# A change to a kernel

A Trainium2 kernel in raw Bass. Each change is traced through the code before it is run; then its result is given, and at the end why.

## The inputs

From the reference program:

~~~python
D_MODEL = 1024
BATCH = 1
SEQ = 512
DEPTH = 1
CONV_CH = D_MODEL
CONV_WIDTH = 31
HEAD_DIM = 64
N_Q_HEADS = D_MODEL // HEAD_DIM
N_KV_HEADS = N_Q_HEADS // 8
GROUP = N_Q_HEADS // N_KV_HEADS
WINDOW = 128
ROT_DIM = HEAD_DIM // 4
ROPE_THETA = 500000.0
W_CONV_COLS = 2 * CONV_CH
W_Q_COLS = N_Q_HEADS * HEAD_DIM
W_KV_COLS = N_KV_HEADS * HEAD_DIM
W_GATE_COLS = 2 * D_MODEL
IN_COLS = W_CONV_COLS + W_Q_COLS + 2 * W_KV_COLS + W_GATE_COLS
N_EXPERTS = 32
TOP_K = 4
D_EXPERT = D_MODEL
SWIGLU_LIMIT = 7.0
SWIGLU_ALPHA = 1.702
EXPERT_BLOCK = 128
RMS_EPS = 1e-5
LN_EPS = 1e-5
kernel_name = "hybrid_conformer_swa_sink_moe_block"
F32 = jnp.float32
_drawn_inputs = setup_inputs
def setup_inputs(seed: int = 0) -> dict:
    key = jax.random.key(seed)
    ks = jax.random.split(key, 20)
    L, D, C, E, F = DEPTH, D_MODEL, CONV_CH, N_EXPERTS, D_EXPERT
    nrm = lambda k, shape, fan: jax.random.normal(k, shape, F32) * (fan ** -0.5)
    x = jax.random.normal(ks[0], (BATCH, SEQ, D), F32)
    positions = jnp.broadcast_to(jnp.arange(SEQ, dtype=jnp.int32), (BATCH, SEQ))
    return {
        "x": x,
        "positions": positions,
        "g_mix_norm": 1.0 + 0.02 * jax.random.normal(ks[1], (L, D), F32),
        "w_in": nrm(ks[2], (L, D, IN_COLS), D),
        "w_dw": nrm(ks[3], (L, CONV_WIDTH, C), CONV_WIDTH),
        "b_dw": 0.01 * jax.random.normal(ks[4], (L, C), F32),
        "g_conv_ln": 1.0 + 0.02 * jax.random.normal(ks[5], (L, C), F32),
        "b_conv_ln": 0.01 * jax.random.normal(ks[6], (L, C), F32),
        "w_conv_out": nrm(ks[7], (L, C, D), C),
        "attn_sinks": 0.5 * jax.random.normal(ks[8], (L, N_Q_HEADS), F32),
        "w_attn_out": nrm(ks[9], (L, N_Q_HEADS * HEAD_DIM, D), N_Q_HEADS * HEAD_DIM),
        "w_out": nrm(ks[10], (L, D, D), D),
        "g_ffn_norm": 1.0 + 0.02 * jax.random.normal(ks[11], (L, D), F32),
        "w_router": nrm(ks[12], (L, D, E), D),
        "b_router": 0.01 * jax.random.normal(ks[13], (L, E), F32),
        "w_mlp1": nrm(ks[14], (L, E, D, 2 * F), D),
        "b_mlp1": 0.01 * jax.random.normal(ks[15], (L, E, 2 * F), F32),
        "w_mlp2": nrm(ks[16], (L, E, F, D), F),
        "b_mlp2": 0.01 * jax.random.normal(ks[17], (L, E, D), F32),
        "g_final": 1.0 + 0.02 * jax.random.normal(ks[18], (D,), F32),
    }
def setup_inputs(seed=0):
    import zlib
    import numpy as np
    out = dict(_drawn_inputs(seed))
    spreads = {}
    factors = {'b_conv_ln': 2.803, 'attn_sinks': 5.901, 'b_mlp1': 8.0, 'b_mlp2': 8.0, 'g_final': 2.906}
    for name, (base, spread) in spreads.items():
        noise = np.random.default_rng([zlib.crc32(name.encode()), seed]).standard_normal(out[name].shape)
        drawn = base * np.exp(spread * noise) if base else spread * noise
        out[name] = __import__('jax').numpy.asarray(drawn.astype(out[name].dtype))
    for name, factor in factors.items():
        out[name] = (out[name] * factor).astype(out[name].dtype)
    return out
~~~

## The kernel

This version passes the check below. Parts that the changes do not touch are left out, as marked.

~~~python
from contextlib import ExitStack
import numpy as np
import concourse.bass as bass
from concourse import mybir
F32 = mybir.dt.float32
F32R = mybir.dt.float32r
BF16 = mybir.dt.bfloat16
I32 = mybir.dt.int32
ALU = mybir.AluOpType
ACT = mybir.ActivationFunctionType
AX = mybir.AxisListType
P = 128
D = 1024
SEQ = 512
# ... lines 15 to 20 stand in the diff
KV = 2
HD = 64
WIN = 128
SCALE = HD ** -0.5
EPS = 1e-5
E = 32
TOPK = 4
CAP = 96
G = 32
NG = CAP // G
K_EACH = 4
PAIRS = KB // 2
FC = 256
LIMIT = 7.0
ALPHA = 1.702
# ... lines 36 to 51 stand in the diff
K_P = K_HALFPI + 1
K_E = K_P + 1
K_TILE = K_E + E
K_SEG = K_TILE + TT
K_W = K_SEG + P
B_TRI, B_ONE, B_SLOT = 0, 128, 256
HOT = NG * P + CAP
B_TOK = B_SLOT + HOT
B_W = B_TOK + TT * 3
V_DW, V_BDW, V_GLN, V_BLN, V_GMIX, V_BR = 0, 248, 256, 264, 272, 280
V_W = 281
TWO_PI = 2.0 * np.pi
PI_A = 6.28125
PI_B = float(np.floor((TWO_PI - PI_A) * 2**20) / 2**20)
# ... lines 66 to 72 stand in the diff
SKIPPED = 4096.0
class Tensors:
    pass
class Chain:
    def __init__(self, eng, sem):
        self.eng, self.sem, self.n = eng, sem, 0
    def add(self, ins):
        ins.then_inc(self.sem, 1)
        self.n += 1
    def sync(self, back=0, base=0):
        self.eng.wait_ge(self.sem, base + self.n - back)
    def link(self, ins, base=0):
        self.add(ins)
        self.sync(0, base)
def at(ap3, i):
    return ap3[:, bass.ds(i, 1), :].rearrange("p a n -> p (a n)")
# ... lines 89 to 92 left out
def rotated(t, j):
    return t.kT[:, j, WIN:] if j < KV else t.qT[:, j - KV, :]
def bias_part(x):
    return x % TT, x // TT, (0, 1, 2, 3, 6, 7, 0, 1)[x]
def gated_bias(pe, t, x):
    j, c, b = bias_part(x)
    pe.matmul(t.bank[b][:, :], t.gT[:, j, :], t.b2[:, c * SEQ:(c + 1) * SEQ], start=True, stop=True).then_inc(t.s_bias, 1)
# ... lines 100 to 102 left out
def dense_half(nc, t):
    bank = t.bank
    ident = t.kf[:, K_ID:K_ID + P]
    eps = t.eps[:, 0:1]
    with nc.Block() as block:
        @block.sync
        def _(sp):
# ... lines 110 to 115 left out
            with sp.Fori(1, C_KV // NSLOT) as r:
                for s in range(NSLOT):
                    sp.wait_ge(t.s_prod, (r - 1) * NSLOT + s + 1)
                    sp.dma_start(t.wring[:, s, :], t.d_dense[bass.ds(r * NSLOT + s, 1)].rearrange("a p n -> (a p) n")).then_inc(t.s_w[s], 16)
            for n in range(C_KV, C_GATE + NSLOT):
                if n != SKIP:
                    if n - NSLOT != SKIP:
                        sp.wait_ge(t.s_prod, used(n - NSLOT))
                    sp.dma_start(t.wring[:, n % NSLOT, :], t.d_dense[n]).then_inc(t.s_w[n % NSLOT], 16)
            with sp.Fori(C_GATE // NSLOT + 1, N_CHUNK // NSLOT) as r:
                for s in range(NSLOT):
                    sp.wait_ge(t.s_prod, (r - 1) * NSLOT + s)
                    sp.dma_start(t.wring[:, s, :], t.d_dense[bass.ds(r * NSLOT + s, 1)].rearrange("a p n -> (a p) n")).then_inc(t.s_w[s], 16)
            sp.wait_ge(t.s_prod, used(C_WOUT - 1))
# ... lines 130 to 135 left out
            sp.wait_ge(t.s_prod, used(N_CHUNK - 1))
# ... lines 137 to 141 left out
        @block.gpsimd
        def _(pool):
            pool.memset(t.cT[:, :, 0:HALO], 0.0).then_inc(t.s_zero, 1)
            pool.memset(t.kT[:, :, 0:WIN], 0.0).then_inc(t.s_zero, 1)
            pool.memset(t.v[:, 0, :], 0.0).then_inc(t.s_zero, 1)
            def weight_rest(slot, hi, count):
                pool.wait_ge(t.s_whi, count)
                pool.tensor_tensor(t.wlo[:, slot, :], t.wring[:, slot, :], hi.bitcast(F32), ALU.subtract).then_inc(t.s_wlo, 1)
            def rest(x, hi, lo, k, count):
                pool.wait_ge(t.s_hi, count)
                pool.tensor_tensor(lo[:, k, :], x[:, k, :], hi[:, k, :].bitcast(F32), ALU.subtract).then_inc(t.s_lo, 1)
            def add_rows(which, rows, k):
                if k > 1:
                    pool.wait_ge(t.s_csum, which * (KB - 1) + k - 1)
                total = t.csum[:, which, :]
                pool.tensor_tensor(total, rows[:, 0, :] if k == 1 else total, rows[:, k, :], ALU.add).then_inc(t.s_csum, 1)
            def add_conv(k):
                pool.wait_ge(t.s_conv, k + 1)
                add_rows(0, t.cv, k)
            for n in range(2):
# ... lines 162 to 177 stand in the diff
                i = n - C_GATE - I_MEAN - 1
                for j in range(2 * i, 2 * i + 2) if 0 <= i < 5 else ():
                    x = rotated(t, j)
                    if j == 0:
                        pool.wait_ge(t.s_evac, C_KV + KV)
                    if j >= 2:
# ... lines 184 to 191 stand in the diff
                weight_rest(n % NSLOT, upper(t, n), used(n))
                rest(t.mix, t.mix_hi, t.mix_lo, k, 2 * KB + k + 1)
            for n in range(C_WOUT + 2, N_CHUNK):
                weight_rest(n % NSLOT, upper(t, n), used(n))
        @block.scalar
        def _(act):
            act.dma_start(t.kb32[:, :], t.d_kb).then_inc(t.s_const, 16)
            act.dma_start(t.chan[:, :], t.d_chan).then_inc(t.s_const, 16)
# ... lines 200 to 202 left out
            def weight_upper(slot, hi, loaded):
                act.wait_ge(t.s_w[slot], loaded)
                act.activation(hi, t.wring[:, slot, :], ACT.Copy).then_inc(t.s_whi, 1)
            act.wait_ge(t.s_eps, 1)
            act.activation(t.nv1[:, 0:1], t.eps[:, 0:1], ACT.Sqrt).then_inc(t.s_root, 1)
# ... lines 208 to 210 left out
            for n in range(2):
                weight_upper(n, upper(t, n), 16)
            act.wait_ge(t.s_stat, 1)
            act.activation(t.rstd[:, :], bank[7][:, :], ACT.Sqrt, bias=eps).then_inc(t.s_root, 1)
            for k in range(KB):
                act.wait_ge(t.s_uT, k + 1)
                act.activation(t.u_hi[:, k, :], t.uT[:, k, :], ACT.Copy).then_inc(t.s_hi, 1)
# ... lines 218 to 252 stand in the diff
                for k in range(4 * (i - I_MEAN), 4 * (i - I_MEAN) + 4) if i in (I_MEAN, I_MEAN + 1) else ():
                    act.wait_ge(t.s_cent, k + 1)
                    act.activation(t.xT[:, k, :], t.cv[:, k, :], ACT.Square).then_inc(t.s_lnsq, 1)
                for k in range(4 * (i - I_VAR), 4 * (i - I_VAR) + 4) if i in (I_VAR, I_VAR + 1) else ():
                    act.wait_ge(t.s_lnt, k + 1)
                    act.activation(t.xT[:, k, :], t.cv[:, k, :], ACT.Sigmoid, bias=t.chan[:, V_BLN + k:V_BLN + k + 1],
                                   scale=t.chan[:, V_GLN + k:V_GLN + k + 1]).then_inc(t.s_lns, 1)
# ... lines 260 to 278 stand in the diff
                    act.wait_ge(t.s_pv, u)
                act.activation(t.pT[:, 0, :, :], halves(bank[4][:, :], P), ACT.Copy).then_inc(t.s_ept0, 1)
                act.wait_ge(t.s_pv, u + 1)
                act.activation(heads_of(t.o_hi, u), halves(bank[6][:, 0:2 * WIN], WIN), ACT.Copy).then_inc(t.s_eo, 1)
                if u + 2 < NU:
                    exponentials(u + 2)
                if u == 0:
                    weight_upper((C_COUT + 1) % NSLOT, upper(t, C_COUT + 1), 16 * loads(C_COUT + 1))
                elif u % 2 and u > 1:
                    n = C_COUT + (u + 1) // 2
                    act.wait_ge(t.s_prod, used(n - 2))
                    weight_upper(n % NSLOT, upper(t, n), 16 * loads(n))
            n = C_AOUT + 1
            act.wait_ge(t.s_prod, used(n - 2))
            weight_upper(n % NSLOT, upper(t, n), 16 * loads(n))
# ... lines 294 to 297 left out
            for n in range(C_AOUT + 2, N_CHUNK):
                act.wait_ge(t.s_prod, used(n - 2))
                weight_upper(n % NSLOT, upper(t, n), 16 * loads(n))
                k = n - C_AOUT - 2
                if k < KB:
                    act.wait_ge(t.s_merge, KB + k + 1)
                    act.activation(t.mix_hi[:, k, :], t.mix[:, k, :], ACT.Copy).then_inc(t.s_hi, 1)
            act.activation(t.nv1[:, 0:1], t.eps[:, 0:1], ACT.Sqrt).then_inc(t.s_root, 1)
            for j in range(TT):
# ... lines 307 to 309 left out
                act.activation(t.u2[:, j, :], t.h[:, j, :], ACT.Square, accum_out=t.ss[:, j:j + 1]).then_inc(t.s_ss, 1)
                act.wait_ge(t.s_ss, j + 1)
                act.activation(t.ss[:, j:j + 1], t.ss[:, j:j + 1], ACT.Sqrt, bias=eps, scale=1.0 / D).then_inc(t.s_root, 1)
            for j in range(TT):
                act.wait_ge(t.s_ut, 2 * j + 1)
                act.activation(t.u2T[:, 0:4, j * P:(j + 1) * P], halves(bank[2 * (j % 2)][:, :], P), ACT.Copy).then_inc(t.s_eut0, 1)
            act.wait_ge(t.s_top, 1)
            for j in range(TT):
                act.activation(t.gexp[:, j, :], t.logits[:, j, :], ACT.Exp, bias=t.nv1[:, j:j + 1]).then_inc(t.s_gexp, 1)
        @block.tensor
        def _(pe):
            def parts(out, lhs_hi, lhs_lo, rhs_hi, rhs_lo, start, stop):
                for i, (a, b) in enumerate(((lhs_hi, rhs_hi), (lhs_lo, rhs_hi), (lhs_hi, rhs_lo))):
                    mm = pe.matmul(out, a, b, start=start and i == 0, stop=stop and i == 2)
                return mm
            def product(out, s, hi, count, rhs_hi, rhs_lo, ks=range(KB), ready=False):
                pe.wait_ge(t.s_wlo, count)
                for k in ks:
                    if ready:
                        pe.wait_ge(t.s_lo, k + 1)
                    mm = parts(out, hi[:, k * P:(k + 1) * P], t.wlo[:, s, k * P:(k + 1) * P], rhs_hi[:, k, :], rhs_lo[:, k, :], k == 0, k == KB - 1)
                if KB - 1 in ks:
                    mm.then_inc(t.s_prod, 1)
# ... lines 333 to 339 stand in the diff
                    pe.wait_ge(t.s_masked, 2 * (u - 1))
                for x in range(2):
                    for half in range(2):
                        rows = slice(half * HD, half * HD + HD)
                        mm = pe.matmul(bank[2 * (u % 2) + half][:, x * 2 * WIN:(x + 1) * 2 * WIN], t.qT[rows, hp + x, blk * WIN:(blk + 1) * WIN],
                                       t.kT[rows, kv, blk * WIN:(blk + 2) * WIN], start=True, stop=True)
                mm.then_inc(t.s_score, 1)
# ... lines 347 to 351 left out
            for s in range(NSLOT):
                product(bank[s][:, :], s, upper(t, s), s + 1, t.u_hi, t.u_lo, ready=(s == 0))
            with pe.Fori(1, C_KV // NSLOT) as r:
                for s in range(NSLOT):
                    pe.wait_ge(t.s_evac, r * 4 + s - 3)
                    product(bank[s][:, :], s, upper(t, s), r * 4 + s + 1, t.u_hi, t.u_lo)
            for n in range(C_KV, SKIP):
                pe.wait_ge(t.s_evac, n - 3)
                product(bank[n % NSLOT][:, :], n % NSLOT, upper(t, n), used(n), t.u_hi, t.u_lo)
            for n in range(C_GATE, C_COUT):
                s, i = n % NSLOT, n - C_GATE
                if i == I_MEAN:
                    pe.wait_ge(t.s_csum, KB - 1)
                    pe.matmul(bank[6][:, :], t.kf[:, K_MEAN:K_MEAN + P], t.csum[:, 0, :], start=True, stop=True).then_inc(t.s_stat, 1)
                if i == I_VAR:
# ... lines 367 to 375 stand in the diff
                        mm = pe.transpose(bank[4][:, j * P:(j + 1) * P], t.vT[:, j * P:(j + 1) * P], ident)
                    mm.then_inc(t.s_vt, 1)
                if i >= I_MEAN:
                    for j in range(2 * (i - I_MEAN), min(2 * (i - I_MEAN) + 2, KB + KV)):
                        if j >= 2:
                            pe.wait_ge(t.s_rot, j - 1)
                        else:
                            pe.wait_ge(t.s_v, 1)
                        pe.matmul(bank[4 + j % 2][:, :], t.kf[:, K_ROT:K_ROT + P], rotated(t, j), start=True, stop=True).then_inc(t.s_swap, 1)
            def turn_probs(u):
                pe.wait_ge(t.s_prob, u + 1)
                for kt in (1, 0):
                    if u:
                        pe.wait_ge((t.s_ept0, t.s_ept1)[kt], u)
                    for x in range(4):
                        mm = pe.transpose(bank[4 + kt][:, x * P:(x + 1) * P], t.sm[:, u % 2, x, kt * P:(kt + 1) * P], ident)
                    mm.then_inc(t.s_pt, 1)
            def values(u):
                blk, kv = (u // 2) % 4, u // 8
                pe.wait_ge(t.s_ept0, u + 1)
# ... lines 396 to 401 stand in the diff
                                       t.pT[:, kt, 2 * half:2 * half + 2, :], start=(kt == 0), stop=(kt == 1))
                mm.then_inc(t.s_pv, 1)
            def half_product(x):
                n = C_COUT + x // 2
                if x < 2:
                    pe.wait_ge(t.s_lo, KB + 4 * x + 4)
# ... lines 408 to 414 stand in the diff
                turn_probs(u)
                if u:
                    half_product(u - 1)
                values(u)
            half_product(NU - 1)
            pe.wait_ge(t.s_masked, 2 * NU)
            pe.wait_ge(t.s_olo, NU)
            for n in range(C_AOUT, C_WOUT):
                if n >= C_AOUT + NSLOT:
                    pe.wait_ge(t.s_merge, KB + n - C_AOUT - NSLOT + 1)
                product(bank[n % NSLOT][:, :], n % NSLOT, upper(t, n), used(n), t.o_hi, t.o_lo)
            pe.wait_ge(t.s_merge, 2 * KB)
            for k in range(KB):
                n = C_WOUT + k
                pe.wait_ge(t.s_wlo, used(n))
                pe.wait_ge(t.s_lo, 2 * KB + k + 1)
                for j in range(TT):
                    for c in range(2):
                        tok, col = slice(j * P, (j + 1) * P), slice(c * SEQ, (c + 1) * SEQ)
                        mm = parts(bank[2 * j + c][:, :], t.mix_hi[:, k, tok], t.mix_lo[:, k, tok], upper(t, n)[:, col], t.wlo[:, n % NSLOT, col],
# ... lines 435 to 437 left out
                mm.then_inc(t.s_prod, 1)
# ... lines 439 to 481 left out
        @block.vector
        def _(dve):
# ... lines 484 to 490 left out
            dve.wait_ge(t.s_root, 2)
            step.link(dve.reciprocal(t.rstd[:, :], t.rstd[:, :]))
            for k in range(KB):
                dve.scalar_tensor_tensor(t.uT[:, k, :], t.xT[:, k, :], t.chan[:, V_GMIX + k:V_GMIX + k + 1], t.rstd[:, :],
# ... lines 495 to 499 left out
            step.link(dve.tensor_scalar(t.cos[:, :], t.cos[:, :], ROUND, None, ALU.subtract))
            for part in (PI_A, PI_B, PI_C):
                step.link(dve.scalar_tensor_tensor(t.ang[:, :], t.cos[:, :], -part, t.ang[:, :], ALU.mult, ALU.add))
            step.link(dve.tensor_scalar(t.ang[:, :], t.ang[:, :], 3.1415925, -3.1415925, ALU.min, ALU.max))
            dve.tensor_scalar(t.cos[:, :], t.ang[:, :], -1.0, None, ALU.mult).then_inc(t.s_ang, 1)
            dve.wait_ge(t.s_ang, 1)
            dve.tensor_tensor(t.cos[:, :], t.cos[:, :], t.ang[:, :], ALU.max).then_inc(t.s_ang, 1)
# ... lines 507 to 513 stand in the diff
                def weight(k):
                    return t.chan[:, bass.ds(i * TAPS + V_DW + k, 1)]
                dve.wait_ge(t.s_evac, i * 2 + 2)
# ... lines 517 to 529 stand in the diff
            for k in range(KB):
                dve.tensor_tensor(t.cv[:, k, :], t.cv[:, k, :], bank[6][:, :], ALU.subtract).then_inc(t.s_cent, 1)
            dve.wait_ge(t.s_rope, 2)
            dve.wait_ge(t.s_evac, C_KV + KV)
            for i in range(KB + KV):
                x = rotated(t, i)
                dve.wait_ge(t.s_swap, i + 1)
                step.link(dve.tensor_tensor(t.odd[:, :], bank[4 + i % 2][:, :], t.sin[:, :], ALU.mult))
                dve.wait_ge(t.s_xcos, i + 1)
                dve.tensor_tensor(x, t.xcos[:, i % 2, :], t.odd[:, :], ALU.add).then_inc(t.s_rot, 1)
                dve.wait_ge(t.s_rot, i + 1)
                if i == 2 * (I_VAR - I_MEAN) - 1:
                    dve.wait_ge(t.s_cent, KB)
                    dve.wait_ge(t.s_root, 3)
                    step.link(dve.reciprocal(t.rstd[:, :], t.rstd[:, :]))
                    for k in range(KB):
                        dve.tensor_tensor(t.cv[:, k, :], t.cv[:, k, :], t.rstd[:, :], ALU.mult).then_inc(t.s_lnt, 1)
            def masked(u):
                blk = (u // 2) % 4
# ... lines 549 to 555 stand in the diff
                    dve.tensor_tensor(t.sm[:, u % 2, 2 * half:2 * half + 2, :], halves(bank[2 * (u % 2) + half][:, :], 2 * WIN), mask,
                                      ALU.add).then_inc(t.s_masked, 1)
                dve.wait_ge(t.s_masked, 2 * (u + 1))
                mx, sinks = t.mx[:, u, :], t.sinks[:, 4 * (u // 8 * 2 + u % 2):4 * (u // 8 * 2 + u % 2) + 4]
                step.link(dve.tensor_reduce(mx, t.sm[:, u % 2, :, :], AX.X, ALU.max))
                step.link(dve.scalar_tensor_tensor(mx, mx, SCALE, sinks, ALU.mult, ALU.max))
                step.link(dve.tensor_scalar(t.negm[:, u, :], mx, -1.0, None, ALU.mult))
                dve.tensor_tensor(t.esink[:, u, :], sinks, t.negm[:, u, :], ALU.add).then_inc(t.s_max, 1)
# ... lines 564 to 566 left out
            def gate_conv(k):
                dve.wait_ge(t.s_prod, used(C_COUT + k))
                dve.tensor_tensor(t.mix[:, k, :], bank[7][:, :], t.gates[:, k, :], ALU.mult).then_inc(t.s_merge, 1)
            def probabilities(u):
                dve.wait_ge(t.s_exp, 5 * (u + 1))
                step.link(dve.tensor_tensor(t.rsum[:, u, :], t.rsum[:, u, :], t.esink[:, u, :], ALU.add))
                step.link(dve.reciprocal(t.rsum[:, u, :], t.rsum[:, u, :]))
                for x in range(4):
                    step.add(dve.tensor_scalar(t.sm[:, u % 2, x, :], t.sm[:, u % 2, x, :], t.rsum[:, u, x:x + 1], None, ALU.mult))
                step.sync()
                dve.sem_inc(t.s_prob, 1)
# ... lines 578 to 588 stand in the diff
                dve.wait_ge(t.s_pt, 2 * u + 1)
                if u:
                    dve.wait_ge(t.s_pv, u)
                dve.tensor_copy(t.pT[:, 1, :, :], halves(bank[5][:, :], P)).then_inc(t.s_ept1, 1)
                if u + 2 < NU:
                    masked(u + 2)
                if u + 1 < NU:
                    probabilities(u + 1)
# ... lines 597 to 601 left out
            for k in range(KB):
                dve.wait_ge(t.s_prod, used(C_AOUT + k))
                step.link(dve.tensor_tensor(t.odd[:, :], bank[(C_AOUT + k) % NSLOT][:, :], t.gates[:, KB + k, :], ALU.mult))
                dve.tensor_tensor(t.mix[:, k, :], t.mix[:, k, :], t.odd[:, :], ALU.add).then_inc(t.s_merge, 1)
                dve.wait_ge(t.s_merge, KB + k + 1)
            dve.wait_ge(t.s_x, 16)
            def residual(j):
                if j < TT - 1:
                    dve.wait_ge(t.s_rows, j + 1)
                else:
                    dve.wait_ge(t.s_prod, used(N_CHUNK - 1))
                for c in range(2):
                    dve.tensor_tensor(t.h[:, j, c * SEQ:(c + 1) * SEQ], t.h[:, j, c * SEQ:(c + 1) * SEQ], bank[2 * j + c][:, :], ALU.add).then_inc(t.s_h, 1)
            def normed(j):
                dve.wait_ge(t.s_root, 5 + j)
# ... lines 617 to 630 left out
            dve.tensor_scalar(t.lT[:, :], bank[4][:, 0:P], t.chan[:, V_BR:V_BR + 1], None, ALU.add).then_inc(t.s_lt, 1)
# ... lines 632 to 670 left out
            for m in range(2, -(-SEQ // CAP)):
# ... lines 672 to 710 left out
            dve.tensor_copy(t.first[:, :], bank[4][:, 0:P]).then_inc(t.s_efirst, 1)
def mixture(nc, t):
    bank = t.bank
    ident = t.kf[:, K_ID:K_ID + P]
    PT, PX, PY = (5, 0, 1), (3, 4), (6, 7)
    with nc.Block() as block:
        def expert_of(eng, i):
            return eng.value_load(t.lists[0:1, bass.ds(i, 1)], min_val=0, max_val=E - 1)
        def piece_count(eng):
            return eng.value_load(t.lists[0:1, P:P + 1], min_val=E, max_val=E + MORE)
        @block.sync
        def _(sp):
# ... lines 723 to 725 left out
            with sp.Fori(1, n) as i:
                e = expert_of(sp, i)
                for q in range(PAIRS):
                    sp.wait_ge(t.s_w1used, i * PAIRS + (q + 1 - PAIRS))
                    sp.dma_start(t.w1[:, 2 * q:2 * q + 2, :], t.d_w1[bass.ds(e, 1), q].rearrange("e p a n -> (e p) a n")).then_inc(t.s_w1[q], 16)
                for q in range(2):
                    sp.wait_ge(t.s_w2used, i * 2 + (q - 1))
                    sp.dma_start(t.w2[:, 2 * q:2 * q + 2, :, :],
                                 t.d_w2[bass.ds(e, 1), q].rearrange("e p j a n -> (e p) j a n")).then_inc(t.s_w2[q], 16)
# ... lines 735 to 739 left out
        @block.gpsimd
        def _(pool):
            n = piece_count(pool)
            def gather():
                pool.indirect_dma_start(out=t.xg[:, :], out_offset=None, in_=t.d_u2, in_offset=bass.IndirectOffsetOnAxis(ap=t.gidx[:, 0:1], axis=0),
                                        bounds_check=SEQ - 1, oob_is_err=False).then_inc(t.s_gather, 16)
# ... lines 746 to 749 left out
            with pool.Fori(0, n) as i:
# ... lines 751 to 757 left out
                pool.indirect_dma_start(out=t.d_y, out_offset=bass.IndirectOffsetOnAxis(ap=t.sidx[:, 0:1], axis=0), in_=t.ysb[:, :],
# ... lines 759 to 761 left out
        @block.scalar
        def _(act):
            n = piece_count(act)
            def turn(i):
                act.wait_ge(t.s_xt, i * 2 + 1)
                act.activation(t.xe[:, 0:4, :], halves(bank[PX[0]][:, 0:4 * CAP], CAP), ACT.Copy).then_inc(t.s_xe, 1)
            turn(0)
            with act.Fori(0, n) as i:
                act.wait_ge(t.s_spread, i + 1)
                act.wait_ge(t.s_hfree, i * NG + NG)
                for half in range(2):
                    act.activation(t.b1[:, half * FC:(half + 1) * FC], bank[PY[half]][:, FC:], ACT.Copy).then_inc(t.s_b1, 1)
                for g in range(NG):
                    act.wait_ge(t.s_glu, i * NG + g + 1)
                    act.activation(t.sig[:, g, :], t.hb[:, g, 0:FC], ACT.Sigmoid, scale=ALPHA).then_inc(t.s_sig, 1)
# ... lines 777 to 779 left out
                for g in range(NG):
# ... lines 781 to 784 left out
                    for c in range(4):
                        token = slice(c * G, (c + 1) * G)
                        out = act.activation(t.ysb[g * G:(g + 1) * G, c * FC:(c + 1) * FC], bank[PY[g % 2]][token, 0:FC], ACT.Copy,
                                             scale=t.sgate[token, bass.ds(i * NG + g, 1)])
                    out.then_inc(t.s_ysb, 1)
        @block.tensor
        def _(pe):
            n = piece_count(pe)
            def dispatch(i):
                e = expert_of(pe, i)
                pe.wait_ge(t.s_hot, i + 1)
                for g in range(NG):
                    for j in range(TT):
                        pe.matmul(bank[5][:, 4 * g:4 * g + 3], t.hot[:, j, g * P:(g + 1) * P], t.bring[:, j, bass.ds(e, 1), 3:6].rearrange("p a n -> p (a n)"),
                                  start=(j == 0), stop=(j == TT - 1))
                for j in range(TT):
                    mm = pe.matmul(bank[5][0:CAP, 32:39], t.hot[:, j, NG * P:], t.bring[:, j, bass.ds(e, 1), 0:7].rearrange("p a n -> p (a n)"),
# ... lines 802 to 893 left out
            with pe.Fori(0, n) as i:
# ... lines 895 to 897 left out
                tokens = pe.value_load(t.lists[0:1, bass.ds(i + 2 * P, 1)], min_val=0, max_val=SEQ)
# ... lines 899 to 902 left out
        @block.vector
        def _(dve):
# ... lines 905 to 908 left out
            def find(i, chain, base):
                e = expert_of(dve, i)
                for j in range(TT):
                    ins = dve.tensor_scalar(t.hot[:, j, :], t.kb[:, B_SLOT:B_SLOT + HOT], t.first[:, bass.ds(i, 1)],
                                            t.place[:, j, bass.ds(e, 1)], ALU.add, ALU.is_equal)
                    if j < TT - 1:
                        chain.add(ins)
                chain.sync(0, base)
                ins.then_inc(t.s_hot, 1)
            def slots(i, chain, base):
# ... lines 919 to 921 left out
                chain.sync(0, base)
                dve.wait_ge(t.s_slots, i + 2)
                row, spare = t.rowf[:, 7:8], t.rowf[:, 8:9]
                chain.add(dve.tensor_tensor(row, t.rowf[:, 0:1], t.rowf[:, 1:2], ALU.add))
                chain.link(dve.tensor_scalar(spare, t.rowf[:, 2:3], -SKIPPED, SKIPPED, ALU.mult, ALU.add), base)
                dve.scalar_tensor_tensor(t.gidx[:, :], row, 0.25, spare, ALU.mult, ALU.add).then_inc(t.s_gidx, 1)
                chain.add(dve.tensor_tensor(spare, spare, t.rowf[:, 6:7], ALU.add))
                chain.link(dve.tensor_tensor(t.slot[:, :, 0], t.slot[:, :, 0], t.slot[:, :, 1], ALU.add), base)
                chain.add(dve.tensor_tensor(t.srow[:, bass.ds(i, 1)], row, spare, ALU.add))
                chain.link(dve.tensor_tensor(t.sgate[:, bass.ds(i * NG, NG)], t.slot[:, :, 0], t.slot[:, :, 2], ALU.add), base)
            def pick(i):
                e = expert_of(dve, i)
                dve.tensor_copy(halves(t.pick[:, :], G), t.kf[:, bass.ds(e * 4 + K_ID, 4)].unsqueeze(2).to_broadcast([P, 4, G])).then_inc(t.s_pick, 1)
# ... lines 935 to 937 left out
            def gated(i, g, chain, base):
# ... lines 939 to 947 left out
                chain.link(dve.tensor_scalar(t.hb[:, g, FC:], t.hb[:, g, FC:], LIMIT, -LIMIT, ALU.min, ALU.max), base)
                dve.wait_ge(t.s_glu, i * NG + g + 1)
                chain.link(dve.scalar_tensor_tensor(t.a[:, g, :], t.hb[:, g, FC:], 1.0, t.hb[:, g, 0:FC], ALU.add, ALU.mult), base)
# ... lines 951 to 961 left out
            for x in range(2 * TT):
                j, c, b = bias_part(x)
                half = t.h[:, j, c * SEQ:(c + 1) * SEQ]
# ... lines 965 to 967 left out
            STEPS = 3 + 7 + 2 * NG
            with dve.Fori(0, n) as i:
                step, base = Chain(dve, t.s_step), i * STEPS
                find(i + 1, step, base)
                slots(i + 1, step, base)
# ... lines 973 to 976 left out
                dve.tensor_copy(t.sidx[:, :], t.srow[:, bass.ds(i, 1)]).then_inc(t.s_sidx, 1)
                for g in range(NG):
                    gated(i, g, step, base)
# ... lines 980 to 983 left out
                assert step.n == STEPS, step.n
# ... lines 985 to 991 left out
def finish(nc, t):
    with nc.Block() as block:
        @block.sync
# ... lines 995 to 1001 left out
        @block.scalar
        def _(act):
            act.activation(t.nv1[:, 0:1], t.eps[:, 0:1], ACT.Sqrt).then_inc(t.s_froot, 1)
            for j in range(TT):
                act.wait_ge(t.s_sum, (TOPK - 1) * TT + j + 1)
                act.activation(t.u2[:, j, :], t.h[:, j, :], ACT.Square, accum_out=t.ss[:, j:j + 1]).then_inc(t.s_fss, 1)
                act.wait_ge(t.s_fss, j + 1)
                act.activation(t.ss[:, j:j + 1], t.ss[:, j:j + 1], ACT.Sqrt, bias=t.eps[:, 0:1], scale=1.0 / D).then_inc(t.s_froot, 1)
        @block.vector
# ... lines 1011 to 1025 left out
def build(nc, io):
    with ExitStack() as ctx:
# ... lines 1028 to 1050 left out
        def sem(name):
            return ctx.enter_context(nc.semaphore(name))
# ... lines 1053 to 1056 left out
        t.d_u2 = nc.dram_tensor("u2_rows", (SEQ, D), F32, kind="Internal").ap()
# ... lines 1058 to 1060 left out
        t.qT = halves(big[:, 0:4096], SEQ)
        t.gates = halves(big[:, 4096:12288], SEQ)
        t.cT = halves(big[:, 12288:12288 + KB * CW], CW)
        t.cv = halves(big[:, 16640:20736], SEQ)
        t.kT = halves(big[:, 20736:22016], SEQ + WIN)
# ... lines 1066 to 1068 left out
        t.cv_hi = t.mix_hi = halves(big_r[:, 12288:16384], SEQ)
        t.cv_lo = halves(big_r[:, 16640:20736], SEQ)
        xT, xT_r = rounded("xT", [P, 4096])
        t.xT = halves(xT[:, :], SEQ)
        t.u2 = halves(xT[:, :], D)
        t.early = (t.u2, halves(big[:, 0:4096], D), halves(big[:, 4096:8192], D))
        t.o_lo = halves(xT_r[:, :], SEQ)
        uT, uT_r = rounded("uT", [P, 4096])
        t.uT = halves(uT[:, :], SEQ)
        t.h = halves(uT[:, :], D)
        t.o_hi = t.u_lo = halves(uT_r[:, :], SEQ)
# ... lines 1080 to 1086 left out
        t.mix = t.u2T = halves(mix[:, :], SEQ)
        t.u_hi = t.mix_lo = halves(mix_r[:, :], SEQ)
# ... lines 1089 to 1092 left out
        sm, sm_r = rounded("sm", [P, 2048])
        t.sm = sm[:, :].rearrange("p (u x n) -> p u x n", u=2, x=4)
        t.gffn, t.b2 = sm[:, 0:1024], sm[:, 1024:2048]
        t.gfin = t.gffn
        t.hi_early = (sm_r[:, 0:1024], sm_r[:, 1024:2048])
# ... lines 1098 to 1103 left out
        t.xcos = halves(angles[:, :], 512)
        t.hi_late = (rope_r[:, :], angles_r[:, :])
        t.rstd, t.odd, t.b1 = (sb(x, [P, 512]) for x in ("rstd", "odd", "b1"))
        t.kf, t.kb, t.chan = sb("kf", [P, K_W]), sb("kb", [P, B_W], BF16), sb("chan", [P, V_W])
        t.sinks, t.wr, t.eps = sb("sinks_sb", [P, HEADS]), sb("wr", [P, KB * E]), sb("eps", [P, 1])
        t.negm, t.rsum, t.esink, t.mx = (sb(x, [P, NU, 4]) for x in ("negm", "rsum", "esink", "mx"))
        t.ss, t.nv1, t.room = (sb(x, [P, TT]) for x in ("ss", "nv1", "room"))
        t.lT, t.diag, t.first = (sb(x, [P, P]) for x in ("lT", "diag", "first"))
        t.gT = halves(t.odd[:, :], P)
# ... lines 1113 to 1122 left out
        t.bank = [ctx.enter_context(nc.psum_tensor(f"bank{i}", [P, 512], F32)) for i in range(8)]
# ... lines 1124 to 1131 left out
        t.s_hi = sem("s_hi")
# ... lines 1133 to 1138 left out
        t.s_root = sem("s_root")
        t.s_ang = sem("s_ang")
        t.s_rope = sem("s_rope")
        t.s_prod = sem("s_prod")
        t.s_evac = sem("s_evac")
        t.s_gated = sem("s_gated")
        t.s_cent = sem("s_cent")
        t.s_lnt = sem("s_lnt")
        t.s_lns = sem("s_lns")
        t.s_ln = sem("s_ln")
        t.s_max = sem("s_max")
        t.s_exp = sem("s_exp")
# ... lines 1151 to 1164 left out
        t.s_rot = sem("s_rot")
        t.s_swap = sem("s_swap")
        t.s_conv = sem("s_conv")
# ... lines 1168 to 1173 left out
        t.s_lt = sem("s_lt")
        t.s_sel = sem("s_sel")
        t.s_gate = sem("s_gate")
        t.s_gT = sem("s_gT")
        t.s_acc = sem("s_acc")
        t.s_bias = sem("s_bias")
        t.s_diag = sem("s_diag")
        t.s_first = sem("s_first")
# ... lines 1182 to 1187 stand in the diff
        t.s_u2out = sem("s_u2out")
        t.s_list = sem("s_list")
        t.s_listrow = sem("s_listrow")
        t.s_rows = sem("s_rows")
        t.s_xcos = sem("s_xcos")
        t.s_lna = sem("s_lna")
        t.s_blank = sem("s_blank")
# ... lines 1195 to 1268 left out
def lay_out(a):
# ... lines 1270 to 1275 left out
    conv_value, conv_gate, wq, wk, wv, gates = np.split(w_in, np.cumsum([D, D, D, KV * HD, KV * HD]), axis=1)
    pairs = np.stack([blocks(conv_value), blocks(conv_gate)], 1).reshape(16, P, D)
    twice = np.concatenate([wk[:, 0:HD], wk[:, 0:HD], wk[:, HD:], wk[:, HD:]], 1)
    dense = np.concatenate([
        pairs, blocks(wq), blocks(twice), blocks(wv), np.zeros((1, P, D), np.float32), blocks(gates),
        blocks(a["w_conv_out"][0]), blocks(a["w_attn_out"][0]), a["w_out"][0].reshape(KB, P, D)])
    kf, kb = constants()
    w_dw = a["w_dw"][0].reshape(TAPS, KB, P).transpose(2, 1, 0).reshape(P, KB * TAPS)
    router_bias = np.tile(a["b_router"][0], TT).reshape(P, 1)
    chan = np.concatenate([w_dw] + [by_channel(a[x][0]) for x in ("b_dw", "g_conv_ln", "b_conv_ln", "g_mix_norm")] + [router_bias], 1)
    sinks = a["attn_sinks"][0].reshape(4, 2, 2).transpose(0, 2, 1).reshape(HEADS)
    b1 = a["b_mlp1"][0].reshape(E, 2, 4, FC).transpose(0, 2, 1, 3).reshape(4 * E, 2 * FC)
    return {
        "d_kf": kf, "d_kb": kb, "d_dense": dense, "d_chan": chan,
        "d_x": a["x"][0], "d_xT": a["x"][0].T.reshape(KB, P, SEQ).transpose(1, 0, 2),
        "d_pos": a["positions"].astype(np.int32).reshape(SEQ), "d_sinks": sinks,
# ... lines 1292 to 1297 left out
def kernel(**inputs):
# ... lines 1299 to 1303 left out
    io["out"] = nc.dram_tensor("out_rows", (SEQ, D), F32, kind="ExternalOutput").ap()
    build(nc, io)
    r = run(nc, [{f"in_{k}": v for k, v in arrays.items()}], core_ids=[0])
    return r.results[0]["out_rows"].reshape(1, SEQ, D)
~~~

## The check

Each version is built for the chip and then run in the instruction-level simulator with its race detector on. The run must end, and the outputs must be finite and agree with the reference within bounds. A version can fail by a data race, a semaphore race, a deadlock, NaN or inf, wrong values, a read of memory that it has not written, or a refusal by the build. The simulator fills memory that was never written with NaN and refuses most reads of bytes that still belong to an earlier tile.

## Change 1, to the kernel above

~~~diff
--- before.py
+++ after.py
@@ -15,6 +15,8 @@
 TT = SEQ // P
 KB = D // P
 TAPS = 31
+TAPS_V = 25
+TAPS_P = TAPS - TAPS_V
 HALO = TAPS - 1
 CW = SEQ + HALO
 HEADS = 16
@@ -36,16 +38,19 @@
 MORE = (SEQ * TOPK) // CAP
 NSLOT = 4
 LIST = 3
-I_MEAN, I_VAR = 10, 13
+I_MEAN, I_VAR = 7, 11
 NU = 16
 C_CONV, C_Q, C_KV, C_GATE, C_COUT, C_AOUT, C_WOUT, N_CHUNK = 0, 16, 24, 28, 44, 52, 60, 68
 SKIP = 27
+C_LATE = C_COUT - 2
 def used(n):
     return n + 1 if isinstance(n, int) and n < SKIP else n
 def loads(n):
     return n // NSLOT + 1 - (n > SKIP and n % NSLOT == SKIP % NSLOT)
 def upper(t, n):
-    return (t.hi_early if n < C_COUT else t.hi_late)[(used(n) - 1) % 2]
+    return (t.hi_early if n < C_LATE else t.hi_late)[(used(n) - 1) % 2]
+def gate_bank(n):
+    return {C_COUT - 3: 6, C_COUT - 2: 7, C_COUT - 1: 6}.get(n, n % NSLOT)
 K_ID, K_MEAN, K_ONE, K_ROT, K_MASK = 0, 128, 256, 384, 512
 K_FREQ = K_MASK + 512
 K_HALFPI = K_FREQ + 1
@@ -66,7 +71,10 @@
 PI_C = float(TWO_PI - PI_A - PI_B)
 ROUND = 1.5 * 2.0**23
 MASKED = -1e30
-CONV_SUM = (C_KV, C_KV + 1, C_KV + 2, C_GATE + 2, C_GATE + 5, C_GATE + 9, C_GATE + I_MEAN + 1)
+TAP_AT = {first + x: (block, x) for block, first in enumerate((4, 8, 12, 15, 19, 23, 26, 31)) for x in range(3)}
+TAP_AT.update({28: (6, 1), 29: (6, 2)})
+del TAP_AT[SKIP]
+SUM_AT = {18: (1, 2), 22: (3,), 30: (4, 5), 34: (6,), 35: (7,)}
 UNROUTED = 4096.0
 NOWHERE = 1024.0
 ROWS = SEQ * TOPK
@@ -162,16 +170,18 @@
                 weight_rest(n, upper(t, n), n + 1)
             for k in range(KB):
                 rest(t.uT, t.u_hi, t.u_lo, k, k + 1)
-            for n in range(2, NSLOT):
-                weight_rest(n, upper(t, n), n + 1)
-            with pool.Fori(1, C_KV // NSLOT) as r:
-                for s in range(NSLOT):
-                    weight_rest(s, upper(t, s), r * NSLOT + s + 1)
-            for n in range(C_KV, C_COUT):
+            def third_sum(i, part):
+                for x in range(max(1, 2 * part), 2 * part + 2):
+                    pool.wait_ge(t.s_tapped, i * TAPS_P + x + 1)
+                    pool.wait_ge(t.s_third, i * (TAPS_P - 1) + x - 1)
+                    pool.tensor_tensor(t.odd[:, :], t.odd[:, :], t.xcos[:, x % 2, :], ALU.add).then_inc(t.s_third, 1)
+            for n in range(2, C_COUT):
                 if n != SKIP:
                     weight_rest(n % NSLOT, upper(t, n), used(n))
-                if n in CONV_SUM:
-                    add_conv(CONV_SUM.index(n) + 1)
+                if n in TAP_AT:
+                    third_sum(*TAP_AT[n])
+                for k in SUM_AT.get(n, ()):
+                    add_conv(k)
                 for k in {I_MEAN + 2: range(1, 4), I_MEAN + 3: range(4, KB)}.get(n - C_GATE, ()):
                     pool.wait_ge(t.s_lnsq, k + 1)
                     add_rows(1, t.xT, k)
@@ -184,8 +194,10 @@
                         pool.wait_ge(t.s_rot, j - 1)
                     pool.tensor_tensor(t.xcos[:, j % 2, :], x, t.cos[:, :], ALU.mult).then_inc(t.s_xcos, 1)
             for k in range(KB):
+                if k == KB // 2:
+                    weight_rest(C_COUT % NSLOT, upper(t, C_COUT), used(C_COUT))
                 rest(t.cv, t.cv_hi, t.cv_lo, k, KB + k + 1)
-            for n in range(C_COUT, C_AOUT + 2):
+            for n in range(C_COUT + 1, C_AOUT + 2):
                 weight_rest(n % NSLOT, upper(t, n), used(n))
             for k in range(KB):
                 n = C_AOUT + 2 + k
@@ -218,35 +230,63 @@
             act.wait_ge(t.s_ang, 2)
             act.activation(t.sin[:, :], t.ang[:, :], ACT.Sin).then_inc(t.s_rope, 1)
             act.activation(t.cos[:, :], t.cos[:, :], ACT.Sin, bias=t.kf[:, K_HALFPI:K_HALFPI + 1], scale=-1.0).then_inc(t.s_rope, 1)
-            with act.Fori(0, C_Q // NSLOT) as r:
-                for s in range(NSLOT):
-                    act.wait_ge(t.s_prod, r * 4 + s + 1)
-                    if s % 2 == 0:
-                        act.activation(t.cT[:, bass.ds(r * 2 + s // 2, 1), HALO:CW].rearrange("p a n -> p (a n)"), bank[s][:, :], ACT.Copy).then_inc(t.s_evac, 1)
-                    else:
-                        act.activation(at(t.gates, r * 2 + s // 2 + KB), bank[s][:, :], ACT.Sigmoid).then_inc(t.s_evac, 1)
-                    weight_upper((s + 2) % 4, upper(t, s), (r + (s + 2) // 4) * 16 + 16)
-            with act.Fori(0, KB // NSLOT) as r:
-                for s in range(NSLOT):
-                    act.wait_ge(t.s_prod, r * 4 + s + C_Q + 1)
-                    act.activation(at(t.qT, r * 4 + s), bank[s][:, :], ACT.Copy).then_inc(t.s_evac, 1)
-                    weight_upper((s + 2) % 4, upper(t, s), (r + C_Q // 4 + (s + 2) // 4) * 16 + 16)
+            def taps(i, part):
+                for x in range(2 * part, 2 * part + 2):
+                    k = TAPS_V + x
+                    if x == 0:
+                        act.wait_ge(t.s_tap, i * (TAPS_V + 2) + 1)
+                    elif i or x > 2:
+                        act.wait_ge(t.s_third, i * (TAPS_P - 1) + max(x - 2, 0))
+                    act.activation(t.xcos[:, x % 2, :] if x else t.odd[:, :], t.cT[:, i, k:k + SEQ], ACT.Copy,
+                                   scale=t.chan[:, V_DW + i * TAPS + k:V_DW + i * TAPS + k + 1]).then_inc(t.s_tapped, 1)
+            for n in range(C_KV):
+                act.wait_ge(t.s_prod, n + 1)
+                source = bank[n % NSLOT][:, :]
+                if n >= C_Q:
+                    act.activation(t.qT[:, n - C_Q, :], source, ACT.Copy).then_inc(t.s_evac, 1)
+                elif n % 2 == 0:
+                    act.activation(t.cT[:, n // 2, HALO:CW], source, ACT.Copy).then_inc(t.s_evac, 1)
+                else:
+                    act.activation(t.gates[:, n // 2 + KB, :], source, ACT.Sigmoid).then_inc(t.s_evac, 1)
+                weight_upper((n + 2) % NSLOT, upper(t, n + 2), 16 * loads(n + 2))
+                if n + 2 in TAP_AT:
+                    taps(*TAP_AT[n + 2])
             for n, out in ((C_KV, t.kT[:, 0, WIN:]), (C_KV + 1, t.kT[:, 1, WIN:]), (C_KV + 2, t.vT[:, :])):
                 act.wait_ge(t.s_prod, n + 1)
                 act.activation(out, bank[n % NSLOT][:, :], ACT.Copy).then_inc(t.s_evac, 1)
                 m = n + 2 if n + 2 < SKIP else n + 3
                 weight_upper(m % NSLOT, upper(t, m), 16 * loads(m))
+                if m in TAP_AT:
+                    taps(*TAP_AT[m])
+            def exponentials(u):
+                act.wait_ge(t.s_max, u + 1)
+                for x in range(4):
+                    act.activation(t.sm[:, u % 2, x, :], t.sm[:, u % 2, x, :], ACT.Exp, bias=t.negm[:, u, x:x + 1],
+                                   scale=SCALE, accum_out=t.rsum[:, u, x:x + 1]).then_inc(t.s_exp, 1)
+                act.activation(t.esink[:, u, :], t.esink[:, u, :], ACT.Exp).then_inc(t.s_exp, 1)
+            def upper_rows(ks):
+                for k in ks:
+                    act.wait_ge(t.s_ln, k + 1)
+                    act.activation(t.cv_hi[:, k, :], t.cv[:, k, :], ACT.Copy).then_inc(t.s_hi, 1)
             for n in range(C_GATE, C_COUT):
                 i = n - C_GATE
                 if i == I_VAR:
                     act.wait_ge(t.s_stat, 3)
                     act.activation(t.rstd[:, :], bank[7][:, :], ACT.Sqrt, bias=eps).then_inc(t.s_root, 1)
+                if n == C_COUT - 2:
+                    exponentials(0)
                 act.wait_ge(t.s_prod, used(n))
                 if i >= KB:
                     act.wait_ge(t.s_gated, i - KB + 1)
-                act.activation(t.gates[:, i, :], bank[n % NSLOT][:, :], ACT.Sigmoid).then_inc(t.s_evac, 1)
+                act.activation(t.gates[:, i, :], bank[gate_bank(n)][:, :], ACT.Sigmoid).then_inc(t.s_evac, 1)
+                if n + 2 == C_LATE:
+                    act.wait_ge(t.s_rot, KB + KV)
                 if n + 2 < C_COUT:
                     weight_upper((n + 2) % NSLOT, upper(t, n + 2), 16 * loads(n + 2))
+                if n == C_COUT - 2:
+                    upper_rows(range(KB // 2))
+                    if n + 2 in TAP_AT:
+                        taps(*TAP_AT[n + 2])
                 if i == 0:
                     act.wait_ge(t.s_vt, 1)
                     act.activation(t.v[:, 1:, :], halves(bank[4][:, :], P), ACT.Copy).then_inc(t.s_v, 1)
@@ -260,19 +300,9 @@
                     act.wait_ge(t.s_lns, k + 1)
                     act.activation(t.cv[:, k, :], t.cv[:, k, :], ACT.Identity, bias=t.chan[:, V_BLN + k:V_BLN + k + 1],
                                    scale=t.chan[:, V_GLN + k:V_GLN + k + 1]).then_inc(t.s_lna, 1)
-            def exponentials(u):
-                act.wait_ge(t.s_max, u + 1)
-                for x in range(4):
-                    act.activation(t.sm[:, u % 2, x, :], t.sm[:, u % 2, x, :], ACT.Exp, bias=t.negm[:, u, x:x + 1],
-                                   scale=SCALE, accum_out=t.rsum[:, u, x:x + 1]).then_inc(t.s_exp, 1)
-                act.activation(t.esink[:, u, :], t.esink[:, u, :], ACT.Exp).then_inc(t.s_exp, 1)
-            exponentials(0)
-            for k in range(KB):
-                act.wait_ge(t.s_ln, k + 1)
-                act.activation(t.cv_hi[:, k, :], t.cv[:, k, :], ACT.Copy).then_inc(t.s_hi, 1)
-            act.wait_ge(t.s_rot, KB + KV)
             weight_upper(C_COUT % NSLOT, upper(t, C_COUT), 16 * loads(C_COUT))
             exponentials(1)
+            upper_rows(range(KB // 2, KB))
             for u in range(NU):
                 act.wait_ge(t.s_pt, 2 * u + 2)
                 if u:
@@ -333,7 +363,7 @@
             def scores(u):
                 hp, blk, kv = (u // 8) * 4 + (u % 2) * 2, (u // 2) % 4, u // 8
                 if u < 2:
-                    pe.wait_ge(t.s_evac, used(C_COUT - 3) if u == 0 else used(C_COUT - 1))
+                    pe.wait_ge(t.s_evac, used(C_COUT - 4))
                     pe.wait_ge(t.s_rot, KV + 2 if u == 0 else KV + KB)
                     pe.wait_ge(t.s_zero, 3)
                 if u >= 2:
@@ -367,9 +397,15 @@
                     pe.wait_ge(t.s_csum, 2 * (KB - 1))
                     pe.matmul(bank[7][:, :], t.kf[:, K_MEAN:K_MEAN + P], t.csum[:, 1, :], start=True, stop=True).then_inc(t.s_stat, 1)
                 pe.wait_ge(t.s_evac, n - 3 if n < C_GATE + 3 else n - NSLOT)
+                if n == C_COUT - 3:
+                    pe.wait_ge(t.s_cent, KB)
+                if n == C_COUT - 2:
+                    pe.wait_ge(t.s_root, 3)
                 if n == C_COUT - 1:
-                    scores(0)
-                product(bank[s][:, :], s, upper(t, n), used(n), t.u_hi, t.u_lo)
+                    pe.wait_ge(t.s_evac, used(C_COUT - 3))
+                product(bank[gate_bank(n)][:, :], s, upper(t, n), used(n), t.u_hi, t.u_lo)
+                if n >= C_COUT - 3 and n < C_COUT - 1:
+                    scores(n - C_COUT + 3)
                 if i == 0:
                     pe.wait_ge(t.s_evac, SKIP)
                     for j in range(TT):
@@ -396,6 +432,8 @@
                 pe.wait_ge(t.s_ept1, u + 1)
                 if u:
                     pe.wait_ge(t.s_olo, u)
+                else:
+                    pe.wait_ge(t.s_evac, used(C_COUT - 1))
                 for half in range(2):
                     for kt in range(2):
                         mm = pe.matmul(bank[6][half * HD:(half + 1) * HD, 0:2 * WIN], t.v[:, blk + kt, kv * HD:(kv + 1) * HD],
@@ -408,7 +446,6 @@
                 elif x % 2 == 0:
                     pe.wait_ge(t.s_merge, x // 2)
                 product(bank[7][:, :], n % NSLOT, upper(t, n), used(n), t.cv_hi, t.cv_lo, ks=range(x % 2 * 4, x % 2 * 4 + 4))
-            scores(1)
             for u in range(NU):
                 if u + 2 < NU:
                     scores(u + 2)
@@ -507,7 +544,7 @@
             dve.wait_ge(t.s_zero, 1)
             with dve.Fori(0, KB) as i:
                 conv = Chain(dve, t.s_tap)
-                base = i * (TAPS + 1)
+                base = i * (TAPS_V + 2)
                 row, even, odd = at(t.cv, i), bank[5][:, :], bank[6][:, :]
                 def tap(k):
                     return t.cT[:, bass.ds(i, 1), k:k + SEQ].rearrange("p a n -> p (a n)")
@@ -517,13 +554,15 @@
                 conv.link(dve.tensor_tensor(tap(HALO), tap(HALO), at(t.gates, i + KB), ALU.mult), base)
                 conv.add(dve.tensor_scalar(even, tap(0), weight(0), t.chan[:, bass.ds(i + V_BDW, 1)], ALU.mult, ALU.add))
                 conv.add(dve.tensor_scalar(odd, tap(1), weight(1), None, ALU.mult))
-                for k in range(2, TAPS):
+                for k in range(2, TAPS_V):
                     acc = odd if k % 2 else even
                     conv.sync(1, base)
-                    conv.add(dve.scalar_tensor_tensor(row if k == TAPS - 1 else acc, tap(k), weight(k), acc, ALU.mult, ALU.add))
+                    conv.add(dve.scalar_tensor_tensor(row if k == TAPS_V - 1 else acc, tap(k), weight(k), acc, ALU.mult, ALU.add))
                 conv.sync(0, base)
-                assert conv.n == TAPS + 1
-                dve.tensor_tensor(row, odd, row, ALU.add).then_inc(t.s_conv, 1)
+                conv.link(dve.tensor_tensor(row, odd, row, ALU.add), base)
+                assert conv.n == TAPS_V + 2
+                dve.wait_ge(t.s_third, i * (TAPS_P - 1) + TAPS_P - 1)
+                dve.tensor_tensor(row, row, t.odd[:, :], ALU.add).then_inc(t.s_conv, 1)
                 dve.wait_ge(t.s_conv, i + 1)
                 dve.sem_inc(t.s_gated, 1)
             dve.wait_ge(t.s_stat, 2)
@@ -549,7 +588,7 @@
                 mask = t.kf[:, K_MASK + 256 * (blk == 0):K_MASK + 256 * (blk == 0) + 256].unsqueeze(1).to_broadcast([P, 2, 2 * WIN])
                 dve.wait_ge(t.s_score, u + 1)
                 if u == 0:
-                    dve.wait_ge(t.s_prod, used(C_COUT - 1))
+                    dve.wait_ge(t.s_prod, used(C_COUT - 3))
                 if u >= 2:
                     dve.wait_ge(t.s_pt, 2 * (u - 1))
                 for half in range(2):
@@ -578,11 +617,9 @@
             def silu(k):
                 dve.wait_ge(t.s_lna, k + 1)
                 dve.tensor_tensor(t.cv[:, k, :], t.cv[:, k, :], t.xT[:, k, :], ALU.mult).then_inc(t.s_ln, 1)
-            for k in range(KB // 2):
+            for k in range(KB):
                 silu(k)
             masked(0)
-            for k in range(KB // 2, KB):
-                silu(k)
             probabilities(0)
             masked(1)
             for u in range(NU):
@@ -1182,6 +1219,8 @@
         t.s_efirst = sem("s_efirst")
         t.s_dve = sem("s_dve")
         t.s_tap = sem("s_tap")
+        t.s_third = sem("s_third")
+        t.s_tapped = sem("s_tapped")
         t.s_zero = sem("s_zero")
         t.s_scat = sem("s_scat")
         t.s_x = sem("s_x")
~~~

### Trace

1. Hunks in order.
- Constants: `TAPS_V = 25`, `TAPS_P = 6`.
- `I_MEAN, I_VAR = 7, 11`; new `C_LATE = 42`, and `gate_bank` maps chunks 41, 42, 43 to banks 6, 7, 6.
- `CONV_SUM` becomes `TAP_AT` and `SUM_AT`.
- Pool: `third_sum` on `t.odd`, `t.xcos`, `s_tapped`, `s_third`; one unrolled loop over n = 2..43.
- Pool: `weight_rest` of chunk 44 moves into the middle of the `rest` loop.
- Scalar: `taps` writes `t.odd` and `t.xcos`; chunk loops are unrolled; `exponentials(0)` and the first half of `upper_rows` move into the gate loop.
- Scalar: the old positions are removed, with the `s_rot` wait moved.
- PE: `scores` waits change, gate products change banks, `scores(0)` and `scores(1)` move, and `values` gets an `s_evac` wait.
- DVE: 25 taps per block, then `row` plus `t.odd` after `s_third`; the `masked` wait changes; `silu` runs through first.
- Two new semaphores.

2. `TAP_AT` by hand. The firsts 4, 8, 12, 15, 19, 23, 26, 31 give three entries each:
- 4,5,6 for block 0; 8,9,10 for block 1; 12,13,14 for block 2; 15,16,17 for block 3.
- 19,20,21 for block 4; 23,24,25 for block 5.
- 26, 27, 28 for block 6, then 28 becomes (6,1), 29 becomes (6,2) and 27 is deleted.
- 31, 32, 33 for block 7.

Twenty-four keys and eight blocks: every block has all three parts. The table is complete.

3. DVE count in a block: one link for the gating multiply, two adds for taps 0 and 1, k = 2..24 gives 23, and one link for `row` = `odd` + `row`. That is 27 = `TAPS_V + 2`, so the assertion holds and `base = i * 27` agrees with the scalar wait `i * (TAPS_V + 2) + 1`.

4. Can `t.odd` be overwritten by `taps(i, 0)` while DVE still reads it for block i-1? The scalar wait needs `s_tap` at 27i + 1. That increment is the gating multiply of block i, which follows `dve.wait_ge(t.s_conv, i + 1)` of the block before. The read of `t.odd` carries the `s_conv` increment, so it has finished.

5. The `t.xcos` pair. For i = 0, x = 1 and x = 2 write slots 1 and 0 without a wait. `t.xcos` lies over `angles`, whose allocation details are left out. The only printed earlier users of the angle are DVE, which finishes its `s_ang` steps before the scalar wait of 2, and the scalar's own Sin, issued before the evacuations that raise `s_evac` to 2; DVE waits for those before the `s_tap` increment that `taps(0, 0)` waits for. For x = 3 the wait is `s_third` ≥ 1, meaning pool has consumed slot 1 from x = 1. For x = 5 it is 3, after pool used x = 3. For block 3, x = 1 and 2 wait for 15 = 3·5, all of block 2. Reuse is ordered both ways.

6. Pool side. Part 0 has `range(1, 2)`, so x = 1 waits `s_tapped` ≥ 6i + 2 and `s_third` ≥ 5i. Part 1 has x = 2, 3; part 2 has x = 4, 5, with `s_tapped` ≥ 6i + 6 and `s_third` ≥ 5i + 4. Five increments per block match the DVE wait 5i + 5. Pool's self-dependence through `t.odd` carries a wait each time. Both new semaphores have one incrementing engine each, so no wait is met ambiguously.

7. Liveness on the first trips. Scalar at n = 2 runs `taps(0, 0)` after `weight_upper` of chunk 4. It waits for `s_tap` 1, which needs `s_evac` 2, already incremented at n = 0 and 1. At n = 3 and 4 it issues parts 1 and 2. Pool at n = 4, 5, 6 consumes them; chunk 6 has its upper part from scalar n = 4. At n = 6, `taps(1, 0)` waits for `s_tap` 28, which needs DVE past block 0, needing `s_third` 5 from pool at n = 6. Pool can reach that. No cycle here.

8. A middle trip: block 6. Scalar's K/V loop takes n = 24 with m = 26 (part 0), n = 25 with m = 28 (part 1), and n = 26 with m = 29 (part 2). After it `s_tapped` is 7·6 = 42. Pool meets the parts at 26, 28 and 29, its waits ending at 42. This closes.

9. The last trip: which scalar iteration issues block 7? Chunks 31, 32, 33 are prepared in the gate loop, at n = 29, 30, 31, through `n + 2`. The lines there are:
`if n == C_COUT - 2:` / `upper_rows(range(KB // 2))` / `if n + 2 in TAP_AT:` / `taps(*TAP_AT[n + 2])`.
The indentation puts the `TAP_AT` test inside the `n == C_COUT - 2` branch. That branch runs only at n = 42, where n + 2 = 44, and 44 is not a key. At n = 29, 30 and 31 nothing calls `taps`.

10. Does another call supply it? The first loop covers n + 2 = 2..25, the K/V loop covers m = 26, 28, 29. `taps` appears nowhere else, and `s_tapped` is a name that the diff creates, so the left-out, unchanged lines cannot increment it. Its final value is 42.

11. Consequence. Pool's loop at n = 31 does `weight_rest(3, ..., 31)` and then `third_sum(7, 0)`, which waits `s_tapped` ≥ 7·6 + 2 = 44. It never arrives. Pool stops there. DVE in block 7 waits `s_third` ≥ 40 and has only 35. PE at n = 32 needs `s_wlo` ≥ 32, which pool never gives, since its 31st lower part was the last. Scalar at n = 32 then waits `s_prod` ≥ 32. SP waits on `s_prod` as well. Every schedule ends here.

12. Could something else surface before chunk 32? `add_conv` at 18 takes k = 1, 2 (`s_conv` ≥ 3), at 22 k = 3 (≥ 4), and at 30 k = 4, 5 (≥ 6); those blocks are complete by then. DVE's accumulators are banks 5 and 6, while products up to chunk 31 use banks 0 to 3 and the V transpose uses bank 4. No bank is shared. The upper buffers for n + 2 are rewritten after `s_prod` n + 1, as before. The per-partition scale `t.chan[:, ...]` is a legal [P, 1] SBUF operand of an ACTIVATE, as the Trainium skill's page "ScalarE: Activation LUTs" states.

13. Remaining places, after the stop: gate banks 6 and 7 at chunks 41 to 43 wait for `s_cent` and `s_root` 3, and bank 6 for the PV product waits for the evacuation of chunk 43. `exponentials(0)` before the wait for chunk 42's product needs `scores(0)` after chunk 41's product, which PE issues first. None of these is reached.

14. Weighing: the only fault found is the missing block 7 taps, and it is certain regardless of timing. No race was found on the path before it. The forecast is that the run hangs with pool waiting for `s_tapped` 44 while the semaphore stands at 42.

Verdict before the run: it deadlocks (chance of passing: 2 in 100).

### Result

The version deadlocked.

~~~text
DeadlockException: Deadlock detected!
simulate(): machine quiescent with 53 timeline(s) still parked — deadlock:
  core 0 I-1677: parked on SemWait { wait: SyncWait { sync_type: semaphore, id: 107, ant_name: Some("s_wlo"), wait_mode: sem_ge_imm, wait_value: Some(32), wait_reg: None }, receive_overhead_ns: 29 }
  core 0 I-1694: parked on DeviceAcq
~~~

## Trying a fix

Step 9 found it, and step 11 predicted `s_wlo` 32. The message, cut after `DeviceAcq`, shows that wait parked without naming its engine. `TAP_AT` needs testing for every gate chunk; the other two `taps` callers are indented correctly.

~~~diff
--- before.py
+++ after.py
@@ -286,6 +286,6 @@
                 if n == C_COUT - 2:
                     upper_rows(range(KB // 2))
-                    if n + 2 in TAP_AT:
-                        taps(*TAP_AT[n + 2])
+                if n + 2 in TAP_AT:
+                    taps(*TAP_AT[n + 2])
                 if i == 0:
                     act.wait_ge(t.s_vt, 1)
~~~

Scalar now issues block 7's three parts at n = 29, 30 and 31, after the upper parts of chunks 31, 32 and 33, so `s_tapped` reaches 48 and `s_third` 40 without a cycle. The risk lies in what the hang hid: gate banks 6 and 7, the moved scores and exponentials, and the reuse of `t.xcos` as weight space. Their printed waits appear to close, so a pass is likely. Chance of passing: 87 in 100.

The patched version passed the check.

The run confirms that block 7 now gets its three parts and that the check accepts the later gate banks, scores and exponentials together, though not on a chip. The patch cures the fault, adds no `wait_ge` line and gives up no part of the change. The dedented test also runs for the other gate chunks, where `n + 2` is 30 or 34 to 45 and no key, so nothing extra is issued. The printed lines show no other place to mend.

## Why change 1 failed

The deciding rule comes from the code: a `wait_ge` passes only if enough increments are issued. Before the change, DVE ran all 31 taps inside its own `Fori` over the blocks, so no block's taps depended on a table spread over another engine's loops. A chip would hang too; the Trainium skill's page "Debugging Trainium Hangs" lists unsatisfiable semaphore waits as a cause. The failing version was not run on a chip.

The trace in hindsight. The forecast of a deadlock was right, by the right cause. Steps 9 to 11 decided it and hold: the indentation, the search for another call, and the shortage carried on to PE. Step 5 rested partly on left-out lines for the allocation of `angles`. Step 12 gives the count as `s_prod` n + 1 throughout; from chunk 28 on, the scalar engine waits for `used(n)`, which is n. That is still the count of chunk n's own product, so the conclusion stands. The patched version keeps every other changed line and passes, so the order in steps 4 to 7 and the moves in step 13 raise no objection in the simulator.

To carry over. When a table spreads producer calls over several loops, list for every table key the iteration and indentation level that issues it, and compare the semaphore's final count with the consumer's last wait.
